# Rewrite of the interleaving plan for the fox prompt and paged sample attention, with the transposed-probability copies divided between two engines

A Trainium2 kernel in raw Bass, reviewed for correctness before it was run.

## The reference

~~~python
import jax, jax.numpy as jnp
from jax import lax
import numpy as np
D_MODEL = 1024
BATCH = 1
SEQ = 1024
DEPTH = 1
DEC_BATCH = 8
DEC_SEQ = 8
PAST_LEN = 1024
PAGE_SIZE = 128
D_MIX = D_MODEL
HEAD_DIM = 64
H_GLA = (3 * D_MIX) // (8 * HEAD_DIM)
GLA_DK = HEAD_DIM // 2
GLA_DV = HEAD_DIM
GLA_LR = 16
GLA_GATE_NORM = 16.0
GLA_CHUNK = 64
GLA_W = H_GLA * GLA_DV
POOL_WIDTH = D_MIX // 4
POOL_WINDOWS = (2, 4, 8, 16)
POOL_GROUP = POOL_WIDTH // 4
POOL_HIST = 16 - 1
H_FOX = (3 * D_MIX) // (8 * HEAD_DIM)
FOX_W = H_FOX * HEAD_DIM
Q_BLOCK = 128
N_META = 16
EPS = 1e-6
SPLIT_SIZES = (H_GLA * GLA_DK, H_GLA * GLA_DK, GLA_W, GLA_LR, GLA_W,
               POOL_WIDTH, POOL_WIDTH,
               FOX_W, FOX_W, FOX_W, H_FOX, FOX_W)
D_IN = sum(SPLIT_SIZES)
SPLIT_IDX = tuple(sum(SPLIT_SIZES[:i + 1]) for i in range(len(SPLIT_SIZES) - 1))
kernel_name = "hymba_gla_pool_fox_step"
def rmsnorm(x, g):
    xf = x.astype(jnp.float32)
    y = xf * lax.rsqrt(jnp.mean(xf * xf, axis=-1, keepdims=True) + EPS)
    return (y * g.astype(jnp.float32)).astype(x.dtype)
def mixer_inputs(h, pre, wi, w_up, b_gate, bf):
    B, T, _ = h.shape
    (gq, gk, gv, glr, gg, pv, pg, fq, fk, fv, ff, fg) = jnp.split(rmsnorm(h, pre) @ wi, SPLIT_IDX, axis=-1)
    f32 = jnp.float32
    q = gq.reshape(B, T, H_GLA, GLA_DK).astype(f32) * (GLA_DK ** -0.5)
    k = gk.reshape(B, T, H_GLA, GLA_DK).astype(f32)
    v = gv.reshape(B, T, H_GLA, GLA_DV).astype(f32)
    g = (jax.nn.log_sigmoid((glr @ w_up + b_gate).astype(f32)) / GLA_GATE_NORM).reshape(B, T, H_GLA, GLA_DK)
    fq = fq.reshape(B, T, H_FOX, HEAD_DIM)
    fk = fk.reshape(B, T, H_FOX, HEAD_DIM)
    fv = fv.reshape(B, T, H_FOX, HEAD_DIM)
    logf = jax.nn.log_sigmoid((ff + bf).astype(f32))
    return q, k, v, g, gg, pv, pg, fq, fk, fv, logf, fg
def gla_chunked(q, k, v, g, s0):
    B, T, H, _ = q.shape
    dv = v.shape[-1]
    c = GLA_CHUNK if T % GLA_CHUNK == 0 else T
    n = T // c
    def chunks(a):
        return a.reshape(B, n, c, H, a.shape[-1]).transpose(1, 0, 3, 2, 4)
    causal = jnp.tril(jnp.ones((c, c), dtype=bool))
    def step(s, inp):
        qc, kc, vc, gc = inp
        b = jnp.cumsum(gc, axis=2)
        qe = qc * jnp.exp(b)
        ke = kc * jnp.exp(-b)
        a = jnp.where(causal, jnp.einsum('bhtk,bhsk->bhts', qe, ke), 0.0)
        o = jnp.einsum('bhts,bhsv->bhtv', a, vc) + jnp.einsum('bhtk,bhkv->bhtv', qe, s)
        b_end = b[:, :, -1:, :]
        s_new = (jnp.exp(b_end[:, :, 0, :])[..., None] * s
                 + jnp.einsum('bhsk,bhsv->bhkv', kc * jnp.exp(b_end - b), vc))
        return s_new, o
    s, o = lax.scan(step, s0.astype(jnp.float32), (chunks(q), chunks(k), chunks(v), chunks(g)))
    return o.transpose(1, 0, 3, 2, 4).reshape(B, T, H, dv), s
def pool_mix(v, hist, pos0, pw, ps):
    B, T, C = v.shape
    P = POOL_HIST
    ext = jnp.concatenate([hist.astype(jnp.float32), v.astype(jnp.float32)], axis=1)
    c = jnp.concatenate([jnp.zeros((B, 1, C), jnp.float32), jnp.cumsum(ext, axis=1)], axis=1)
    end = c[:, P + 1:P + 1 + T]
    pos = pos0 + jnp.arange(T)
    means = []
    for gi, w in enumerate(POOL_WINDOWS):
        sl = slice(gi * POOL_GROUP, (gi + 1) * POOL_GROUP)
        cnt = jnp.minimum(pos + 1, w).astype(jnp.float32)[None, :, None]
        means.append((end[..., sl] - c[:, P + 1 - w:P + 1 - w + T, sl]) / cnt)
    d = (jnp.concatenate(means, axis=-1) - v.astype(jnp.float32)).reshape(B, T, 4, POOL_GROUP)
    y = jnp.einsum('btgc,gcd->btgd', d, pw.astype(jnp.float32)).reshape(B, T, C) * ps.astype(jnp.float32)
    return y, ext[:, -P:].astype(v.dtype)
def fox_attend(q, fq, pq, k, v, fk, pk):
    s = jnp.einsum('bqhd,bkhd->bhqk', q, k).astype(jnp.float32) * (HEAD_DIM ** -0.5)
    s = s + jnp.swapaxes(fq, 1, 2)[..., :, None] - jnp.swapaxes(fk, 1, 2)[..., None, :]
    s = jnp.where(pq[:, None] >= pk[None, :], s, -jnp.inf)
    p = jax.nn.softmax(s, axis=-1)
    return jnp.einsum('bhqk,bkhd->bqhd', p.astype(v.dtype), v)
def fox_prompt(q, k, v, F):
    B, L, H, d = q.shape
    pos = jnp.arange(L)
    m = slice(0, N_META)
    o_meta = fox_attend(q[:, m], F[:, m], pos[m], k[:, m], v[:, m], F[:, m], pos[m])
    T = L - N_META
    n_blk = T // Q_BLOCK
    def blocks(a):
        return jnp.swapaxes(a[:, N_META:].reshape((B, n_blk, Q_BLOCK) + a.shape[2:]), 0, 1)
    pq = pos[N_META:].reshape(n_blk, Q_BLOCK)
    o_real = lax.map(lambda blk: fox_attend(blk[0], blk[1], blk[2], k, v, F, pos), (blocks(q), blocks(F), pq))
    o_real = jnp.swapaxes(o_real, 0, 1).reshape(B, T, H, d)
    return jnp.concatenate([o_meta, o_real], axis=1)
def mixer_output(h, o_gla, gg, o_pool, pg, o_fox, fg, gla_g, wo, post):
    B, T, _ = h.shape
    dt = h.dtype
    o_gla = rmsnorm(o_gla, gla_g).reshape(B, T, GLA_W).astype(dt)
    y = jnp.concatenate([o_gla * jax.nn.silu(gg),
                         o_pool.astype(dt) * jax.nn.silu(pg),
                         o_fox.reshape(B, T, FOX_W).astype(dt) * jax.nn.silu(fg)], axis=-1) @ wo
    return h + rmsnorm(y, post)
def prompt_layer(h, pre, wi, w_up, b_gate, gla_g, pw, ps, bf, wo, post):
    B = h.shape[0]
    q, k, v, g, gg, pv, pg, fq, fk, fv, logf, fg = mixer_inputs(h, pre, wi, w_up, b_gate, bf)
    m = slice(0, N_META)
    r = slice(N_META, None)
    s0 = jnp.zeros((B, H_GLA, GLA_DK, GLA_DV), jnp.float32)
    o_m, s_m = gla_chunked(q[:, m], k[:, m], v[:, m], g[:, m], s0)
    o_r, s_gla = gla_chunked(q[:, r], k[:, r], v[:, r], g[:, r], s_m)
    o_gla = jnp.concatenate([o_m, o_r], axis=1)
    o_pool, hist = pool_mix(pv, jnp.zeros((B, POOL_HIST, POOL_WIDTH), pv.dtype), 0, pw, ps)
    o_fox = fox_prompt(fq, fk, fv, jnp.cumsum(logf, axis=1))
    h = mixer_output(h, o_gla, gg, o_pool, pg, o_fox, fg, gla_g, wo, post)
    return h, fk, fv, logf, s_gla, hist
def sample_layer(h, k_pages, v_pages, lf_pages, page_table, s_gla, hist, pre, wi, w_up, b_gate, gla_g, pw, ps, bf, wo, post):
    B, T, _ = h.shape
    q, k, v, g, gg, pv, pg, fq, fk, fv, logf, fg = mixer_inputs(h, pre, wi, w_up, b_gate, bf)
    past = page_table.shape[1] * k_pages.shape[1]
    o_gla, s_new = gla_chunked(q, k, v, g, s_gla)
    o_pool, hist_new = pool_mix(pv, hist, past, pw, ps)
    kp = k_pages[page_table].reshape(B, past, H_FOX, HEAD_DIM)
    vp = v_pages[page_table].reshape(B, past, H_FOX, HEAD_DIM)
    lp = lf_pages[page_table].reshape(B, past, H_FOX).astype(jnp.float32)
    F = jnp.cumsum(jnp.concatenate([lp, logf], axis=1), axis=1)
    keys = jnp.concatenate([kp.astype(fk.dtype), fk], axis=1)
    vals = jnp.concatenate([vp.astype(fv.dtype), fv], axis=1)
    pos = jnp.arange(past + T)
    o_fox = fox_attend(fq, F[:, past:], pos[past:], keys, vals, F, pos)
    h = mixer_output(h, o_gla, gg, o_pool, pg, o_fox, fg, gla_g, wo, post)
    return h, fk, fv, logf, s_new, hist_new
def setup_inputs(seed: int = 0) -> dict:
    key = jax.random.key(seed)
    ks = jax.random.split(key, 24)
    n_pages = PAST_LEN // PAGE_SIZE
    n_used = DEC_BATCH * n_pages
    n_phys = (n_used * 5) // 4
    nrm = jax.random.normal
    page_table = jax.random.permutation(ks[0], n_phys)[:n_used].reshape(DEC_BATCH, n_pages).astype(jnp.int32)
    fox_bias_base = jnp.linspace(1.0, 4.0, H_FOX)[None, :]
    return {
        "x_prompt": nrm(ks[1], (BATCH, SEQ, D_MODEL), jnp.float32),
        "x_sample": nrm(ks[2], (DEC_BATCH, DEC_SEQ, D_MODEL), jnp.float32),
        "cache_fox_k": nrm(ks[3], (DEPTH, n_phys, PAGE_SIZE, H_FOX, HEAD_DIM), jnp.float32),
        "cache_fox_v": nrm(ks[4], (DEPTH, n_phys, PAGE_SIZE, H_FOX, HEAD_DIM), jnp.float32),
        "cache_fox_logf": jax.nn.log_sigmoid(2.0 + 0.5 * nrm(ks[5], (DEPTH, n_phys, PAGE_SIZE, H_FOX), jnp.float32)),
        "state_gla": 0.5 * nrm(ks[6], (DEPTH, DEC_BATCH, H_GLA, GLA_DK, GLA_DV), jnp.float32),
        "state_pool": nrm(ks[7], (DEPTH, DEC_BATCH, POOL_HIST, POOL_WIDTH), jnp.float32),
        "page_table": page_table,
        "meta_tokens": nrm(ks[8], (N_META, D_MODEL), jnp.float32),
        "norm_pre": 1.0 + 0.05 * nrm(ks[9], (DEPTH, D_MODEL), jnp.float32),
        "norm_post": 1.0 + 0.05 * nrm(ks[10], (DEPTH, D_MODEL), jnp.float32),
        "w_in": nrm(ks[11], (DEPTH, D_MODEL, D_IN), jnp.float32) * D_MODEL ** -0.5,
        "gla_w_up": nrm(ks[12], (DEPTH, GLA_LR, H_GLA * GLA_DK), jnp.float32) * GLA_LR ** -0.5,
        "gla_b_gate": 0.1 * nrm(ks[13], (DEPTH, H_GLA * GLA_DK), jnp.float32),
        "gla_norm": 1.0 + 0.05 * nrm(ks[14], (DEPTH, GLA_DV), jnp.float32),
        "pool_w": nrm(ks[15], (DEPTH, 4, POOL_GROUP, POOL_GROUP), jnp.float32) * POOL_GROUP ** -0.5,
        "pool_scale": 1.0 + 0.1 * nrm(ks[16], (DEPTH, POOL_WIDTH), jnp.float32),
        "fox_b_f": fox_bias_base + 0.3 * nrm(ks[17], (DEPTH, H_FOX), jnp.float32),
        "w_out": nrm(ks[18], (DEPTH, D_MIX, D_MODEL), jnp.float32) * D_MIX ** -0.5,
    }
def reference(x_prompt, x_sample, cache_fox_k, cache_fox_v, cache_fox_logf, state_gla, state_pool, page_table,
              meta_tokens, norm_pre, norm_post, w_in, gla_w_up, gla_b_gate, gla_norm, pool_w, pool_scale,
              fox_b_f, w_out):
    B, _, D = x_prompt.shape
    meta = jnp.broadcast_to(meta_tokens.astype(x_prompt.dtype)[None], (B, N_META, D))
    h_p = jnp.concatenate([meta, x_prompt], axis=1)
    h_s = x_sample
    kp_l, vp_l, lfp_l, sgp_l, spp_l = [], [], [], [], []
    ks_l, vs_l, lfs_l, sgs_l, sps_l = [], [], [], [], []
    for l in range(DEPTH):
        w = (norm_pre[l], w_in[l], gla_w_up[l], gla_b_gate[l], gla_norm[l], pool_w[l], pool_scale[l],
             fox_b_f[l], w_out[l], norm_post[l])
        h_p, kp, vp, lfp, sgp, spp = prompt_layer(h_p, *w)
        h_s, ks, vs, lfs, sgs, sps = sample_layer(h_s, cache_fox_k[l], cache_fox_v[l], cache_fox_logf[l],
                                                  page_table, state_gla[l], state_pool[l], *w)
        kp_l.append(kp); vp_l.append(vp); lfp_l.append(lfp); sgp_l.append(sgp); spp_l.append(spp)
        ks_l.append(ks); vs_l.append(vs); lfs_l.append(lfs); sgs_l.append(sgs); sps_l.append(sps)
    return (h_p[:, N_META:], h_s,
            jnp.stack(kp_l), jnp.stack(vp_l), jnp.stack(lfp_l), jnp.stack(sgp_l), jnp.stack(spp_l),
            jnp.stack(ks_l), jnp.stack(vs_l), jnp.stack(lfs_l), jnp.stack(sgs_l), jnp.stack(sps_l))
_drawn_inputs = setup_inputs
def setup_inputs(seed=0):
    import zlib
    import numpy as np
    out = dict(_drawn_inputs(seed))
    spreads = {}
    factors = {'cache_fox_logf': 3.956}
    for name, (base, spread) in spreads.items():
        noise = np.random.default_rng([zlib.crc32(name.encode()), seed]).standard_normal(out[name].shape)
        drawn = base * np.exp(spread * noise) if base else spread * noise
        out[name] = __import__('jax').numpy.asarray(drawn.astype(out[name].dtype))
    for name, factor in factors.items():
        out[name] = (out[name] * factor).astype(out[name].dtype)
    return out
~~~

## The kernel before

This version passed the check below.

Parts that the change does not touch are left out, as marked.

~~~python
from contextlib import ExitStack
import concourse.bass as bass
from concourse import mybir
F32 = mybir.dt.float32
F32R = mybir.dt.float32r
BF16 = mybir.dt.bfloat16
I32 = mybir.dt.int32
ALU = mybir.AluOpType
ACT = mybir.ActivationFunctionType
AX = mybir.AxisListType
P = 128
D = 1024
KT = D // P
SEQ, NMETA = 1024, 16
NB, TS = 8, 8
LP = NMETA + SEQ
NS = NB * TS
NT = LP + NS
TH = NT // 3
NTILE = SEQ // P
H, HD = 6, 64
DK, DV = 32, 64
LR = 16
PAGE, NPAGE = 128, 8
PAST = PAGE * NPAGE
HIST = 15
CH = 64
NCH = SEQ // CH
EPS = 1e-6
GATE = 1.0 / 16.0
NEG = -1e30
SLOT = 384
W_GQ, W_GK, W_GV, W_LR, W_GG = 0, 192, 384, 768, 784
W_PV, W_PG, W_FQ, W_FK, W_FV, W_FF, W_FG = 1168, 1424, 1680, 2064, 2448, 2832, 2838
CHUNKS = [[(W_LR, 0, LR), (W_FF, LR, H)]]
# ... lines 36 to 42 left out
CHUNKS += [[(W_PG + P * i, 0, P)] for i in range(2)]
CHUNKS += [[(W_FG + P * i, 0, P)] for i in range(3)]
CHUNKS += [[(W_FQ + 2 * P, 0, P)]]
C_LF, C_GV, C_PV, C_GKA, C_GQA, C_QKB = 0, 1, 4, 6, 7, 8
C_FK, C_FV, C_GG, C_PG, C_FG = 9, 14, 17, 20, 22
NCHUNK = len(CHUNKS)
C_FQ = [12, 13, NCHUNK - 1]
GATES = list(range(C_GG, C_FG + 3))
GBLOCKS = [(NMETA + P * j, P) for j in range(NTILE)] + [(LP, NS), (0, NMETA)]
PIECES = [(NMETA, SLOT), (NMETA + SLOT, SLOT), (NMETA + 2 * SLOT, NT - NMETA - 2 * SLOT)]
def side_jobs():
    s = {c: [] for c in range(NCHUNK)}
    s[1] = [("gate", g, t) for g in range(2) for t in range(3)]
    s[6] = []
    s[4] = [("v_rows", b) for b in range(10)] + [("hist",), ("pool_last", 0), ("logf_rows",), ("page_prefix",)]
    s[5] = [("pool_last", 1)] + [("pool", 0, i) for i in range(3)]
    s[6] += [("pool", 1, i) for i in range(3)]
    s[8] = [("kd_rows", i) for i in range(5)] + [("state", 0)]
    gla = [("sample_q",)]
    for j in range(NTILE):
        if j:
            gla += [("out", j - 1)]
        gla += [("scores", j), ("state", 2 * j + 1), ("state", 2 * j + 2)]
    gla += [("sample_scores",), ("out", 7), ("sample_out",), ("sample_state", 0), ("sample_state", 1)]
    for c in range(4):
        s[9 + c] = gla[len(gla) * c // 4:len(gla) * (c + 1) // 4]
    s[13] = [("meansq", i, q) for i in range(3) for q in range(3)]
    s[14] = [("k_rows", t) for t in range(9)]
    s[16] = [("fv_rows", t) for t in range(10)]
    return s
STEPS = {1: (1, 10), 4: (2, 24), 5: (17, 24), 6: (14, 24), 8: (12, 24), 13: (8, 20), 14: (12, 24), 16: (6, 24)}
SIDE = side_jobs()
def p1_chunks(j):
    m = NMETA + P * (j + 1)
    n = -(-m // 512)
    edges = [(m * i // n + 15) // 16 * 16 for i in range(n)] + [m]
    return list(zip(edges[:-1], edges[1:]))
QUARTER = 256
QUARTERS = [(p, q) for p in range(3) for q in range(4)]
P1_UNITS = [(j, c) for j in range(NTILE) for c in range(len(p1_chunks(j)))]
def score_width(j):
    return NMETA + P * (j + 1)
def turn_units(p, q):
    return [(p, q, s) for s in range(q + 2)]
SAMPLE_THIRDS = [(0, 344), (344, 688), (688, 1024)]
def sample_bunches():
    bunches = []
    for b in range(NB):
        keys = [("R", ("page_kT", b, i, p), 0.45) for i in range(2) for p in range(3)]
        scores = [("R", ("s_scores", b, i), 0.6) for i in range(3)]
        turns = [("R", ("s_probsT", b - 1, 0), 0.45), ("R", ("s_probsT", b - 1, 1), 0.55)] if b else []
        attend = [("R", ("s_attend", b - 1), 2.0)] if b else []
        loads = [("L", (b + 1, i), 0.0) for i in range(3)] if 1 <= b < NB - 1 else []
        back = [("R", ("s_outT", b - 2), 0.2)] if b > 1 else []
        bunches.append(back + keys[:2] + turns[:1])
        bunches.append(keys[2:4] + turns[1:])
        bunches.append(keys[4:])
        bunches.append(attend + loads[:1] + scores[:1])
        bunches.append(loads[1:] + scores[1:])
    last = NB - 1
    bunches.append([("R", ("s_outT", last - 1), 0.2), ("R", ("s_probsT", last, 0), 0.5), ("R", ("s_probsT", last, 1), 0.6)])
    return bunches + [[("R", ("s_attend", last), 2.0)], [("R", ("s_outT", last), 0.2)]]
def plan():
    steps, late = [], []
    def scored(p, q):
        return [(p, j, c) for j, c in P1_UNITS if j // 2 == q]
    def score(p, j, c):
        c0, c1 = p1_chunks(j)[c]
        items = [("S", ("P1", p, j, c))]
        if c + 1 == len(p1_chunks(j)):
            items.append(("N", (p, j)))
            late.append(("M", (p, j)))
        return items, (c1 - c0) / 450 + 0.2
    for u in scored(0, 0):
        items, cost = score(*u)
        steps.append((items, cost, 0.0))
    ends, behind = 0, None
    def last_values(unit):
        return [("V", unit), ("R", ("sum",) + unit[:2])]
    for n_q, (p, q) in enumerate(QUARTERS):
        if (p, q) == (2, 2):
            ends = len(steps) + 1
        steps.append((late, 0.0, 2.0))
        late = []
        if behind:
            steps.append((last_values(behind), 1.0, 0.0))
        ahead = scored(*QUARTERS[n_q + 1]) if n_q + 1 < len(QUARTERS) else []
        units = turn_units(p, q)
        behind = None
        first = 2 if q == 3 else 0
        for n, unit in enumerate(units):
            now, cost = [("S", ("T",) + unit)], 1.0 if n <= q else 0.4
            if n == 0:
                now.append(("I", (p, q)))
            turn, late = late, []
            shares = [-(-len(ahead) * max(0, n + m - first) // max(1, len(units) - 1 - first)) for m in range(2)]
            for u in ahead[shares[0]:shares[1]]:
                items, c = score(*u)
                now += items
                cost += c
            now += turn
            if behind:
                now.append(("V", behind))
                cost += 1.2
            behind = unit
            steps.append((now, cost, 0.0))
    steps.append((last_values(behind), 1.0, 0.0))
    assert not late
    samples = sample_bunches()
    whole = sum(c for _, c, _ in steps[:ends])
    given, spent, all_samples = 0, 0.0, sum(c for some in samples for _, _, c in some)
    order, done = [], 0.0
    for n, (items, cost, least) in enumerate(steps):
        order += items
        done += cost
        here = 0.0
        while n >= 2 and given < len(samples) and (
                here < least or n + 1 >= ends or spent + sum(c for _, _, c in samples[given]) / 2 < all_samples * done / whole):
            for kind, key, c in samples[given]:
                order.append((kind, key))
                spent += c
                here += c
            given += 1
        order += [(kind, key) for at, kind, key in TAIL if at == n - ends]
    assert given == len(samples)
    for n, t in enumerate(PROJ):
        if n >= 2:
            order.append(("Y", ("proj", t)))
        if n:
            order.append(("E", ("proj", PROJ[n - 1])))
        order.append(("S", ("proj", t)))
    return order + [("E", ("proj", PROJ[-1]))]
PROJ = [NTILE] + list(range(NTILE))
TAIL = [(2, "W", 0), (3, "W", 1), (3, "X", 0), (6, "X", 1), (6, "W", 2), (6, "Y", ("proj", PROJ[0])), (7, "W", 3), (7, "X", 2),
        (7, "Y", ("proj", PROJ[1])), (8, "X", 3), (8, "W", 4), (9, "X", 4), (9, "W", 5), (10, "X", 5), (10, "W", 6),
        (11, "X", 6), (11, "W", 7), (11, "X", 7)]
EARLY_VALUES = 19
PLAN = plan()
RING = [k for c in range(NCHUNK) for k in SIDE[c]] + [k for t, k in PLAN if t == "R"]
RI = {k: i for i, k in enumerate(RING)}
NSIDE = sum(len(SIDE[c]) for c in range(NCHUNK))
SUSERS = [k for t, k in PLAN if t == "S"]
SF = {k: i for i, k in enumerate(SUSERS)}
def slot_of(user):
    return SF[user] % 2
P1S = [k for k in SUSERS if k[0] == "P1"]
TS_ = [k[1:] for k in SUSERS if k[0] == "T"]
TI = {k: i for i, k in enumerate(TS_)}
EXPS = [k for t, k in PLAN if t == "M"]
EI = {k: i for i, k in enumerate(EXPS)}
assert [k for t, k in PLAN if t == "N"] == EXPS and [k for t, k in PLAN if t == "I"] == QUARTERS
def build(nc, a, o):
    with ExitStack() as ctx:
        def sb(name, shape, dt=F32):
            return ctx.enter_context(nc.sbuf_tensor(name, shape, dt))
        def sem(name):
            return ctx.enter_context(nc.semaphore(name))
        YF = sb("YF", [P, 14 * NT])
        Y = YF[:, 0:8 * NT].rearrange("p (s t) -> p s t", t=NT)
        QK = YF[:, 8 * NT:14 * NT].rearrange("p (s t) -> p s t", t=NT)
        xrows = YF[:, 0:9 * D].rearrange("p (t n) -> p t n", n=D)
        VR = sb("VR", [P, 10, 384])
        ident = sb("ident", [P, P])
        identb = sb("identb", [P, P], BF16)
        causal = sb("causal", [P, CH])
        causal_s = sb("causal_s", [NS, NS])
        same_seq = sb("same_seq", [NS, NB])
        page_before = sb("page_before", [NS, NS])
        pmax = sb("pmax", [P, NTILE, 2, 3])
        nm = sb("nm", [P, NTILE, 2])
        smax = sb("smax", [96, 2, 3])
        mask_neg = sb("mask_neg", [P, P], BF16)
        pick_q = sb("pick_q", [TS, 96], BF16)
        mask_new = sb("mask_new", [TS, TS], BF16)
        block_mean = sb("block_mean", [P, P])
        pool_w = sb("pool_w", [P, 2, P])
        small = sb("small", [P, 44])
        gpre = small[:, 0:8]
        bgate = small[:, 8:10]
        gnorm = small[:, 10:11]
        pscale = small[:, 11:13]
# ... lines 224 to 240 left out
        PS = ctx.enter_context(nc.psum_tensor("PS", [P, 8, 512], F32))
        def stage(*tensors):
            with ExitStack() as s:
                return [s.enter_context(nc.sbuf_tensor(n, d, t)) for n, d, t in tensors]
# ... lines 245 to 259 left out
        GW = H * DK + 8
# ... lines 261 to 268 left out
        E = RA[:, :].rearrange("p (s t) -> p s t", t=NT)
# ... lines 270 to 282 left out
        HX = HIST + TS
# ... lines 284 to 305 left out
        nf_d = nc.dram_tensor("minus_F", [NB, H, PAST + TS], F32, kind="Internal").ap()
        nfp_d = nc.dram_tensor("minus_Fp", [H, LP], F32, kind="Internal").ap()
# ... lines 308 to 363 left out
        def ring_take(pe, key):
            n, free, before = place(key)
            if before:
                pe.wait_ge(free, before)
            elif RI[key] >= NSIDE and n >= 6:
                pe.wait_ge(ring_free[n - 6], (NSIDE + 7 - n) // 2)
            return bank(key)
# ... lines 371 to 377 left out
            eng.wait_ge(free, before + 1)
        def chunk_width(c):
            return 32 if c == C_LF else P
        def chunk_psum(c):
            return PS[:, 3 * (c % 2):3 * (c % 2) + 3, 0:TH]
        def thirds(ap):
            return ap.rearrange("p (a t) -> p a t", t=TH)
        def chunk_stored(eng, c):
            eng.wait_ge(in_free[c % 2], c // 2 + 1)
        def s_slot(user):
            n = slot_of(user)
            return PS[:, 2 * n:2 * n + 2, :].rearrange("p b t -> p (b t)")
        def s_head(user, i):
            return PS[:, 2 * slot_of(user) + i, :]
        def s_taken(pe, user):
            if SF[user] < 2:
                return
            last = SUSERS[SF[user] - 2]
            if last[0] == "P1":
                pe.wait_ge(p1_done, P1S.index(last) + 1)
            elif last[0] == "T":
                turned(pe, last[1:])
            else:
                s_emptied(pe, last)
        def s_emptied(eng, user):
            eng.wait_ge(s_free[slot_of(user)], PROJ.index(user[1]) // 2 + 1)
        def s_ready(eng, user):
            eng.wait_ge(s_full, SF[user] + 1)
        def head_rows(h):
            return slice(DK * (h % 4), DK * (h % 4) + DK)
        def group_rows(h):
            return slice(0, P) if h < 4 else slice(0, 64)
        def xcols(t):
            return [(0, P, NMETA + P * t)] if t < NTILE else [(0, NS, LP), (NS, NS + NMETA, 0)]
        def n_of(t):
            return P if t < NTILE else NS + NMETA
        def ycol(t):
            return NMETA + P * t if t < NTILE else LP
        def score_rows(j, i):
            rows, m = (rows_even, rows_odd)[j // 2 % 2], score_width(j)
            at = 2 * score_width(j - 1) if j % 2 else 0
            return rows[:, at + i * m:at + i * m + m]
        def exps_done(eng, p, j):
            eng.wait_ge(exp_done, 2 * EI[p, j] + 2)
        def by_act(unit):
            return unit[2] == 0
        def turned(eng, unit):
            same = [k for k in TS_[:TI[unit] + 1] if by_act(k) == by_act(unit)]
            eng.wait_ge(pt_act if by_act(unit) else pt_dve, len(same))
        def turn_ready(eng, unit):
            s_ready(eng, ("T",) + unit)
            if TI[unit] >= 3:
                eng.wait_ge(pv_done, TI[unit] - 2)
            m = 4 * QUARTER if unit[2] <= unit[1] else QUARTER
            return s_slot(("T",) + unit)[:, 0:m], PT[:, TI[unit] % 3, 0:m]
        def key_blocks(q, s):
            if s == q + 1:
                return [(2 * q + 1, [1])]
            return [(b, [0, 1]) for b in ((NTILE + 1, 0) if s == 0 else (2 * s - 1, 2 * s))]
        def y_quarter(p, q):
            return Y[:, 5 + p, NMETA + QUARTER * q:NMETA + QUARTER * q + QUARTER]
        def o_quarter():
            return PS[:, 4, 0:QUARTER]
        def cache_page(eng, cache, i):
            page = eng.value_load(ptab[0:1, i:i + 1], min_val=0, max_val=cache.shape[0] - 1)
            return cache[bass.ds(page, 1)].rearrange("a p n -> (a p) n")
        XORDER = [NTILE] + list(range(NTILE))
        def x_halves(i):
            t = XORDER[i]
            for half in range(2):
                ks = slice(4 * half, 4 * half + 4)
                src = PS[:, (6, 1)[i % 2] + half, :].rearrange("p (k t) -> p k t", t=P)
                yield 2 * i + half + 1, [(src[:, :, r0:r1], (slice(0, P), ks, slice(col, col + r1 - r0)))
                                         for r0, r1, col in xcols(t)]
        def x_low_done(eng, i):
            eng.wait_ge(xlo_done, 2 * (i + 1))
        def w_low(eng, c):
            eng.wait_ge(whi_done, c + 1)
            if c >= 2:
                eng.wait_ge(in_full, c - 1)
            m = chunk_width(c)
            low = wh[:, 0, :, 32:64] if c == C_LF else wl[:, c % 2, :, 0:m]
            eng.tensor_tensor(low, wr[:, c % 2, :, 0:m], wh[:, c % 2, :, 0:m].bitcast(F32),
                              ALU.subtract).then_inc(wlo_done, 1)
        block = ctx.enter_context(nc.Block())
        w_src = a["w_in"][0].rearrange("(k p) n -> p k n", p=P)
        W_COUNT = []
        for c in range(NCHUNK):
            W_COUNT.append((W_COUNT[c - 2] if c >= 2 else 0) + 16 * len(CHUNKS[c]))
        @block.sync
        def _(sp):
# ... lines 469 to 474 left out
            def load_w(c):
# ... lines 476 to 480 left out
                for col, at_, n in CHUNKS[c]:
                    sp.dma_start(wr[:, c % 2, :, at_:at_ + n], w_src[:, :, col:col + n]).then_inc(d_w[c % 2], 16)
            for i, t in enumerate(XORDER):
                load_x(t)
                if i == 1:
# ... lines 486 to 502 left out
            def outputs(c):
# ... lines 504 to 507 left out
                if c == 4:
# ... lines 509 to 518 left out
                    sp.wait_ge(d_nf, 16 * NB)
                    with nc.allow_non_contiguous_dma(reason="one value per head and sequence"):
                        sp.dma_start(f_last[:, :], nf_d[:, :, PAST - 1].rearrange("b h -> h b")).then_inc(d_fl, 16)
                if c == 6:
# ... lines 523 to 561 left out
                if c == 17:
                    dp, ds = (o["fox_v" + x].rearrange("z b t h d -> (z b t) (h d)") for x in "ps")
                    for t, (col, m) in enumerate(GBLOCKS):
                        drained(sp, ("fv_rows", t))
                        dst = ds if col == LP else dp[col:col + m]
                        sp.dma_start(dst, VR[0:m, t, :]).then_inc(d_out, 16)
            def store_rows(which, src, t, done):
                dp, ds = (o["fox_" + which + x].rearrange("z b t h d -> (z b t) (h d)") for x in "ps")
                if t < NTILE:
                    sp.dma_start(dp[P * t:P * t + P], src[:, t, :]).then_inc(done, 16)
                else:
                    sp.dma_start(dp[P * t:LP], src[0:NMETA, t, :]).then_inc(done, 16)
                    sp.dma_start(ds, src[NMETA:NMETA + NS, t, :]).then_inc(done, 16)
            for c in range(2, NCHUNK):
                load_w(c)
# ... lines 577 to 585 left out
            for b in range(NB):
                u = b % 2
                for g in range(NPAGE):
                    if b:
                        sp.wait_ge(ring_full, RI[("page_kT", b - 1, g // 4, 2)] + 1)
                    sp.dma_start(kpage[:, g, :], cache_page(sp, k_cache, NPAGE * b + g)).then_inc(d_k[g], 16)
                if b == 0:
# ... lines 593 to 595 left out
                if b >= 2:
                    sp.wait_ge(ring_full, RI[("s_probsT", b - 2, 1)] + 1)
                for h in range(H):
                    r = 32 * (h // 2) + TS * (h % 2)
                    sp.dma_start(sprob[r:r + TS, u, :],
                                 nf_d[b, h:h + 1, :].to_broadcast([TS, PAST + TS])).then_inc(d_bias[u], 16)
            wo_src = a["w_out"][0].rearrange("(k p) n -> k p n", p=P)
            drained(sp, ("s_attend", NB - 2))
            for k in range(KT):
                if k == 3:
                    sp.wait_ge(p1_done, len(P1_UNITS))
                elif k == 5:
                    drained(sp, ("s_attend", NB - 1))
                elif k == 6:
                    s_ready(sp, ("T", 2, 2, 3))
                elif k == 7:
                    sp.wait_ge(p1_done, len(P1S))
                sp.dma_start(wo_raw[k], wo_src[k]).then_inc(d_wo[k], 16)
            sp.dma_start(gpost[:, :], a["norm_post"][0:1, :].to_broadcast([P, D])).then_inc(d_post, 16)
            for n, t in enumerate(PROJ):
                m = P if t < NTILE else NS
                rows = slice(P * t, P * t + P)
# ... lines 618 to 622 left out
                for half in range(2):
                    cols = slice(D // 2 * half, D // 2 * half + D // 2)
                    sp.wait_ge(y_done, 2 * n + half + 1)
                    sp.dma_start(y[:, cols], zout[0:m, cols]).then_inc(d_y, 16)
            sp.wait_ge(d_y, 32 * len(PROJ))
            sp.wait_ge(d_k_out, 16 * 10)
            sp.wait_ge(d_state_out, 16 * NB)
# ... lines 630 to 632 left out
        def _(pool):
# ... lines 634 to 641 left out
            g.memset(w_up, 0.0).then_inc(wup_zero, 1)
            def keep(ap, pattern, base, mult, fill=0.0, op=ALU.is_ge, last=False):
                ins = g.affine_select(out=ap, in_=ap, compare_op=op, fill=fill, base=base, pattern=pattern,
                                      channel_multiplier=mult)
                if last:
                    ins.then_inc(consts_set, 1)
                else:
# ... lines 649 to 652 left out
            for m in (ident, identb):
                link(g.memset(m[:, :], 0.0))
                keep(m[:, :], [[-1, P]], 0, 1, 1.0, ALU.not_equal, last=m is identb)
            g.wait_ge(d_idx, 16)
            g.indirect_dma_start(QK[0:NS, 3, 0:PAGE * H], None,
                                 a["cache_fox_logf"][0].rearrange("g p h -> g (p h)"),
                                 bass.IndirectOffsetOnAxis(ap=pidx[:, 0:1], axis=0)).then_inc(d_lf, 16)
# ... lines 660 to 678 left out
            keep(causal[:, :], [[1, CH]], CH, -1)
            keep(causal[0:CH, :], [[1, CH]], 0, -1, last=True)
            link(g.memset(causal_s[:, :], 1.0))
            cs = causal_s[:, :].rearrange("p (b t) -> p b t", t=TS)
# ... lines 683 to 696 left out
            pq = pick_q[:, :].rearrange("p (h i q) -> p h i q", i=4, q=TS)[:, :, 0:2, :]
            keep(pq, [[0, 3], [0, 2], [1, TS]], 0, -1, 1.0, ALU.not_equal, last=True)
            v_cache = a["cache_fox_v"][0].rearrange("g p h d -> g p (h d)")
            def load_values(b, i):
                u = b % 2
                if b >= 2 and i == 0:
                    drained(g, ("s_attend", b - 2))
                for page in range(3 * i, min(3 * i + 3, NPAGE)):
                    g.dma_start(v_pages[u][:, page, :], cache_page(g, v_cache, NPAGE * b + page)).then_inc(d_v[u], 16)
# ... lines 706 to 728 left out
            for kind, key in PLAN:
                if kind == "L":
                    load_values(*key)
                elif kind == "N" and key == (1, NTILE - 1):
                    g.wait_ge(p1_done, 2 * len(P1_UNITS))
                    load_bias(2)
            for n_, t in enumerate(PROJ):
                g.wait_ge(yhi_done, n_ + 1)
                m = P if t < NTILE else NS
# ... lines 738 to 740 left out
        def _(act):
# ... lines 742 to 761 left out
            def x_high(i):
                for n_, parts in x_halves(i):
                    act.wait_ge(xt_full, n_)
                    for src, at in parts:
                        ins = act.activation(xh[at], src, ACT.Copy)
                    ins.then_inc(xhi_done, 1)
            def lf_high(t):
# ... lines 769 to 805 left out
            def drain(key):
# ... lines 807 to 859 left out
                elif kind == "meansq":
# ... lines 861 to 863 left out
                    act.activation(E[:, 3 + i, col:col + m], src[:, 0:m], ACT.Ln, bias=eps[:, :]).then_inc(freed(key), 1)
                elif kind == "k_rows" or (kind == "fv_rows" and key[1] % 2 == 0):
                    t = key[1]
                    dst = k_out if kind == "k_rows" else VR
# ... lines 868 to 872 left out
            def store(c):
                src = chunk_psum(c)
                done = in_free[c % 2]
                if c == C_LF:
                    act.wait_ge(in_full, c + 1)
                    lf_high(2)
                elif C_PV <= c < C_PV + 2:
# ... lines 880 to 882 left out
                    else:
                        act.wait_ge(pool_done, 1)
                    act.activation(thirds(pv), src, ACT.Copy).then_inc(done, 1)
                elif c == C_QKB:
                    act.wait_ge(in_full, c + 1)
                    act.activation(thirds(QK[0:64, 4, :]), src[64:P], ACT.Copy).then_inc(kb_moved, 1)
                elif C_FK <= c < C_FK + 3:
                    act.wait_ge(in_full, c + 1)
                    act.activation(thirds(QK[:, c - C_FK, :]), src, ACT.Copy).then_inc(done, 1)
                elif c in C_FQ:
                    act.wait_ge(in_full, c + 1)
                    if c == C_FQ[2]:
                        act.wait_ge(d_state_out, 16 * NB)
                    act.activation(thirds(QK[:, 3 + C_FQ.index(c), :]), src, ACT.Copy, scale=HD ** -0.5).then_inc(done, 1)
                elif c in GATES:
                    act.wait_ge(in_full, c + 1)
# ... lines 899 to 902 left out
                elif C_FV <= c < C_FV + 3:
                    act.wait_ge(in_full, c + 1)
                    if c == C_FV:
                        drained(act, ("sample_state", 0))
                        drained(act, ("sample_state", 1))
                    act.activation(thirds(Y[:, 5 + c - C_FV, :]), src, ACT.Copy).then_inc(done, 1)
            def extra(c):
                if c == 1:
# ... lines 911 to 942 left out
            for c in range(1, NCHUNK + 1):
# ... lines 944 to 950 left out
                extra(c - 1)
            def exps(p, j):
                act.wait_ge(nm_done, EI[p, j] + 1)
                if p:
# ... lines 955 to 958 left out
            def squares_out(user):
                t = user[1]
                n_ = PROJ.index(t)
                m = P if t < NTILE else NS
                s_ready(act, user)
# ... lines 964 to 969 left out
            def wo_high(k):
                if k == 0:
                    drained(act, ("s_attend", NB - 1))
                elif k == 6:
                    s_ready(act, ("T", 2, 2, 3))
                act.wait_ge(d_wo[k], 16)
                act.activation(woh[:, k, :], wo_raw[k], ACT.Copy).then_inc(wohi_done, 1)
            def y_high(n_):
                t = PROJ[n_]
                m = P if t < NTILE else NS
                if t < NTILE:
                    drained(act, ("sum", 2, t // 2))
                else:
                    drained(act, ("s_outT", NB - 1))
                if n_ >= 2:
                    s_ready(act, ("proj", PROJ[n_ - 2]))
                act.activation(yh[n_ % 2][:, :, 0:m], Y[:, :, ycol(t):ycol(t) + m], ACT.Copy).then_inc(yhi_done, 1)
            for kind, key in PLAN:
                if kind == "Y":
                    y_high(PROJ.index(key[1]))
                elif kind == "W":
                    wo_high(key)
                elif kind == "E":
                    squares_out(key)
                elif kind == "M":
                    exps(*key)
                elif kind == "S" and key[0] == "T" and by_act(key[1:]):
                    src, dst = turn_ready(act, key[1:])
                    act.activation(dst, src, ACT.Copy).then_inc(pt_act, 1)
                elif kind != "R":
                    continue
                elif key[0] == "page_kT":
                    _, b, i, p = key
                    src = ring_ready(act, key)
                    act.activation(kT[:, p, 512 * i:512 * i + 512], src, ACT.Copy).then_inc(freed(key), 1)
                elif key[0] == "s_scores" and key[2] == 2:
                    b = key[1]
                    act.wait_ge(smax_done, b + 1)
                    act.activation(sprob[:, b % 2, :], sprob[:, b % 2, :], ACT.Exp, bias=nmax[0:96, b % 2:b % 2 + 1],
                                   accum_out=rsum[0:96, b % 2:b % 2 + 1]).then_inc(sexp_done, 1)
                elif key[0] == "s_probsT":
                    _, b, part = key
                    u = b % 2
# ... lines 1013 to 1018 left out
        def _(dve):
# ... lines 1020 to 1044 left out
            def x_low(i):
                for n_, parts in x_halves(i):
                    dve.wait_ge(xhi_done, n_)
                    for src, at in parts:
                        ins = dve.tensor_tensor(xl[at], src, xh[at].bitcast(F32), ALU.subtract)
                    ins.then_inc(xlo_done, 1)
            def lf_rest(t):
# ... lines 1052 to 1055 left out
            def w_scale(c):
# ... lines 1057 to 1062 left out
                w = wr[:, c % 2, :, 0:m]
                dve.tensor_tensor(w, w, gpre[:, :, None].to_broadcast([P, KT, m]), ALU.mult).then_inc(wg_done, 1)
            x_scale(0)
            for i in range(9):
# ... lines 1067 to 1081 left out
            dve.wait_ge(wup_zero, 1)
            dve.tensor_reduce(w_up[:, H * DK:H * DK + H, None], ident[0:64, 0:64].rearrange("p (i r) -> p r i", r=32)[:, LR:LR + H, :],
                              AX.X, ALU.add).then_inc(wup_sel, 1)
            dve.wait_ge(wup_high, 1)
# ... lines 1086 to 1095 left out
            def drain(key):
# ... lines 1097 to 1132 left out
                elif kind == "sample_scores":
                    src = ring_ready(dve, key)
                    dve.tensor_tensor(aT[0:NS, 0, :, 0:NS], src[0:NS, 0:384].rearrange("p (h t) -> p h t", h=H),
                                      causal_s[:, None, :].to_broadcast([NS, H, NS]), ALU.mult).then_inc(freed(key), 1)
                    dve.tensor_tensor(kd_seq.rearrange("p h (b k) -> p h b k", b=NB),
                                      kd_rows[0:NS, 8, :].rearrange("p (h k) -> p h k", h=H)[:, :, None, :].to_broadcast(
# ... lines 1139 to 1161 left out
                elif kind == "sample_state":
                    j = key[1]
                    src = ring_ready(dve, key)
                    if j == 0:
                        dve.tensor_tensor(gstate_s, gstate_s, es.rearrange("p (h j) -> p j h", j=2)[
                            :, :, :, None].to_broadcast([P, 2, H, DV]), ALU.mult).then_inc(s0_scaled, 1)
                        dve.wait_ge(s0_scaled, 1)
                    part = gstate_s[:, j]
                    dve.tensor_tensor(part, part, src[:, 0:H * DV].rearrange("p (h v) -> p h v", h=H),
                                      ALU.add).then_inc(freed(key), 1)
            def store(c):
# ... lines 1173 to 1176 left out
                elif C_GV <= c < C_GV + 3:
                    dve.wait_ge(in_full, c + 1)
                    dve.tensor_copy(thirds(Y[:, c - C_GV, :]), src).then_inc(done, 1)
                elif c == C_GKA:
                    dve.wait_ge(in_full, c + 1)
                    dve.wait_ge(kd_exp, 2)
                    dve.tensor_tensor(thirds(E[:, 2, :]), thirds(E[:, 2, :]), src, ALU.mult)
                    dve.tensor_tensor(thirds(E[:, 4, :]), thirds(E[:, 4, :]), src, ALU.mult).then_inc(done, 1)
                elif c == C_GQA:
                    dve.wait_ge(in_full, c + 1)
                    dve.scalar_tensor_tensor(out=thirds(E[:, 0, :]), in0=src, scalar=DK ** -0.5,
                                             in1=thirds(E[:, 0, :]), op0=ALU.mult, op1=ALU.mult).then_inc(done, 1)
                elif c == C_QKB:
                    dve.wait_ge(in_full, c + 1)
# ... lines 1191 to 1194 left out
                    dve.scalar_tensor_tensor(out=thirds(E[0:64, 1, :]), in0=src[0:64], scalar=DK ** -0.5,
                                             in1=thirds(E[0:64, 1, :]), op0=ALU.mult, op1=ALU.mult).then_inc(done, 1)
                    dve.wait_ge(in_free[0], C_QKB // 2 + 1)
                    for x in (gstate[64:P, :, 1, :], q_heads[0][64:P, 4:H, :], q_heads[1][64:P, 4:H, :]):
# ... lines 1199 to 1206 left out
                elif c in GATES:
# ... lines 1208 to 1218 left out
                    else:
# ... lines 1220 to 1222 left out
                        ins = dve.tensor_copy(thirds(y), src)
                    ins.then_inc(done, 1)
                    link(dve.tensor_scalar(g, g, 1.0, None, ALU.add))
                    link(dve.reciprocal(g, g))
# ... lines 1227 to 1264 left out
            def extra(c):
# ... lines 1266 to 1298 left out
                if c == 4:
                    dve.wait_ge(consts_set, 3)
                    dve.tensor_scalar(ftmp[:, 0:LP], fcum[:, 0:LP], -1.0, None, ALU.mult).then_inc(negF_done, 1)
                if c == C_PV:
                    dve.wait_ge(consts_set, 4)
# ... lines 1304 to 1326 left out
            for c in range(1, NCHUNK + 1):
# ... lines 1328 to 1331 left out
                extra(c - 1)
            dve.wait_ge(gated, len(GATES))
            def sample_queries():
                dve.wait_ge(qdiag_zero, 1)
# ... lines 1336 to 1342 left out
            def row_max(user):
                _, p, j, c = user
                c0, c1 = p1_chunks(j)[c]
                if (j, c) == (0, 0):
                    dve.wait_ge(d_nfq if p else d_nfp, 32 * max(p, 1))
                    dve.wait_ge(pmax_low, 1)
                s_ready(dve, user)
# ... lines 1350 to 1354 left out
            def tile_max(p, j):
                dve.wait_ge(p1_done, P1S.index(("P1", p, j, len(p1_chunks(j)) - 1)) + 1)
                if p:
                    exps_done(dve, p - 1, j)
                dve.tensor_reduce(nm[:, j, :, None], pmax[:, j, :, :], AX.X, ALU.max, negate=True).then_inc(nm_done, 1)
            def inverse(p, q):
                exps_done(dve, p, 2 * q + 1)
                if p:
                    dve.wait_ge(ring_full, RI["sum", p - 1, q] + 1)
                two = slice(2 * q, 2 * q + 2)
                dve.reciprocal(row_inv[:, two, :], row_sum[:, two, :]).then_inc(inv_done, 1)
# ... lines 1366 to 1389 left out
            for kind, key in PLAN:
# ... lines 1391 to 1417 left out
                elif key[0] == "s_scores":
# ... lines 1419 to 1426 left out
                    dve.tensor_tensor_reduce(sprob[:, u, c0:c1], src[0:96, 0:c1 - c0], sprob[:, u, c0:c1], 1.0, -3e38,
                                             ALU.add, ALU.max, smax[:, u, i:i + 1]).then_inc(freed(key), 1)
                    if i == 2:
                        for k in range(3):
# ... lines 1431 to 1451 left out
        def _(pe):
# ... lines 1453 to 1681 left out
            for c in range(2, NCHUNK):
                project_in(c)
            def page_kT(key):
                _, b, i, p = key
                out = ring_take(pe, key)
# ... lines 1687 to 1740 left out
            def top_scores(user):
# ... lines 1742 to 1758 left out
                ins.then_inc(s_full, 1)
            def turn(user):
                _, p, q, s = user
                s_taken(pe, user)
# ... lines 1763 to 1774 left out
                ins.then_inc(s_full, 1)
            def attend(unit):
                p, q, s = unit
                n_q = QUARTERS.index((p, q))
                if s == 0 and n_q:
                    pe.wait_ge(o_free, n_q)
                turned(pe, unit)
                pt = PT[:, TI[unit] % 3, :]
# ... lines 1783 to 1841 left out
INPUTS = ["x_prompt", "x_sample", "cache_fox_k", "cache_fox_v", "cache_fox_logf", "state_gla", "state_pool",
          "page_table", "meta_tokens", "norm_pre", "norm_post", "w_in", "gla_w_up", "gla_b_gate", "gla_norm",
          "pool_w", "pool_scale", "fox_b_f", "w_out"]
OUTPUTS = [("y_p", (1, SEQ, D)), ("y_s", (NB, TS, D)), ("fox_kp", (1, 1, LP, H, HD)), ("fox_vp", (1, 1, LP, H, HD)),
# ... lines 1846 to 1848 left out
def kernel(**inputs):
# ... lines 1850 to 1854 left out
    for name in INPUTS:
        x = np.ascontiguousarray(inputs[name])
        arrays[f"in_{name}_dram"] = x
        a[name] = nc.dram_tensor(f"in_{name}_dram", x.shape, mybir.dt.from_np(x.dtype), kind="ExternalInput").ap()
    for name, shape in OUTPUTS:
        o[name] = nc.dram_tensor(f"out_{name}_dram", shape, F32, kind="ExternalOutput").ap()
# ... lines 1861 to 1864 left out
~~~

## The change

The change replaces the cost-weighted scheduler in `plan()` with a fixed layout by quarter. The prompt quarters from `n_q` = 2 on carry set shares of the eight decode sequences' work: key transposes and probability transposes spread between a quarter's turn units, products and scores at its start. The output-projection preparation in `TAIL` is tied to named turn units instead of step offsets. `by_act` now alternates the PSUM-to-`PT` copies between ScalarE and VectorE, so that consecutive turns within a quarter drain on different engines.

~~~diff
--- before.py
+++ after.py
@@ -84,99 +84,79 @@
     return NMETA + P * (j + 1)
 def turn_units(p, q):
     return [(p, q, s) for s in range(q + 2)]
 SAMPLE_THIRDS = [(0, 344), (344, 688), (688, 1024)]
-def sample_bunches():
-    bunches = []
-    for b in range(NB):
-        keys = [("R", ("page_kT", b, i, p), 0.45) for i in range(2) for p in range(3)]
-        scores = [("R", ("s_scores", b, i), 0.6) for i in range(3)]
-        turns = [("R", ("s_probsT", b - 1, 0), 0.45), ("R", ("s_probsT", b - 1, 1), 0.55)] if b else []
-        attend = [("R", ("s_attend", b - 1), 2.0)] if b else []
-        loads = [("L", (b + 1, i), 0.0) for i in range(3)] if 1 <= b < NB - 1 else []
-        back = [("R", ("s_outT", b - 2), 0.2)] if b > 1 else []
-        bunches.append(back + keys[:2] + turns[:1])
-        bunches.append(keys[2:4] + turns[1:])
-        bunches.append(keys[4:])
-        bunches.append(attend + loads[:1] + scores[:1])
-        bunches.append(loads[1:] + scores[1:])
-    last = NB - 1
-    bunches.append([("R", ("s_outT", last - 1), 0.2), ("R", ("s_probsT", last, 0), 0.5), ("R", ("s_probsT", last, 1), 0.6)])
-    return bunches + [[("R", ("s_attend", last), 2.0)], [("R", ("s_outT", last), 0.2)]]
+def sample_keys(b):
+    return [("R", ("page_kT", b, i, p)) for i in range(2) for p in range(3)]
+def sample_turns(b):
+    return [("R", ("s_probsT", b, 0)), ("R", ("s_probsT", b, 1))]
+def sample_products(b):
+    items = [("R", ("s_attend", b - 1))] if b else []
+    items += [("L", (b + 1, i)) for i in range(3)] if 1 <= b < NB - 1 else []
+    return items + ([("R", ("s_scores", b, i)) for i in range(3)] if b < NB else [])
 def plan():
-    steps, late = [], []
+    order = []
     def scored(p, q):
         return [(p, j, c) for j, c in P1_UNITS if j // 2 == q]
     def score(p, j, c):
-        c0, c1 = p1_chunks(j)[c]
-        items = [("S", ("P1", p, j, c))]
-        if c + 1 == len(p1_chunks(j)):
-            items.append(("N", (p, j)))
-            late.append(("M", (p, j)))
-        return items, (c1 - c0) / 450 + 0.2
-    for u in scored(0, 0):
-        items, cost = score(*u)
-        steps.append((items, cost, 0.0))
-    ends, behind = 0, None
-    def last_values(unit):
-        return [("V", unit), ("R", ("sum",) + unit[:2])]
+        if c + 1 < len(p1_chunks(j)):
+            return [("S", ("P1", p, j, c))], []
+        return [("S", ("P1", p, j, c)), ("N", (p, j))], [("M", (p, j))]
+    first = sample_keys(0)
+    late = []
+    for n, u in enumerate(scored(0, 0)):
+        items, exps = score(*u)
+        order += items + first[3 * n:3 * n + 3]
+        late += exps
+    behind = None
     for n_q, (p, q) in enumerate(QUARTERS):
-        if (p, q) == (2, 2):
-            ends = len(steps) + 1
-        steps.append((late, 0.0, 2.0))
+        order += late
         late = []
+        if 2 <= n_q <= NB + 2:
+            order += sample_products(n_q - 2)
         if behind:
-            steps.append((last_values(behind), 1.0, 0.0))
+            order += [("V", behind), ("R", ("sum",) + behind[:2])]
+        behind = None
         ahead = scored(*QUARTERS[n_q + 1]) if n_q + 1 < len(QUARTERS) else []
         units = turn_units(p, q)
-        behind = None
-        first = 2 if q == 3 else 0
+        turns = sample_keys(n_q - 1) if 2 <= n_q <= NB else []
+        if 3 <= n_q <= NB + 2:
+            turns[2:2] = sample_turns(n_q - 3)[:1]
+            turns[5:5] = sample_turns(n_q - 3)[1:]
+        if n_q >= 4:
+            turns += [("R", ("s_outT", n_q - 4))] if n_q - 4 < NB else []
+        after = 2 if q == 3 else 0
+        rooms = max(1, len(units) - 1 - after)
         for n, unit in enumerate(units):
-            now, cost = [("S", ("T",) + unit)], 1.0 if n <= q else 0.4
+            order.append(("S", ("T",) + unit))
             if n == 0:
-                now.append(("I", (p, q)))
-            turn, late = late, []
-            shares = [-(-len(ahead) * max(0, n + m - first) // max(1, len(units) - 1 - first)) for m in range(2)]
-            for u in ahead[shares[0]:shares[1]]:
-                items, c = score(*u)
-                now += items
-                cost += c
-            now += turn
+                order.append(("I", (p, q)))
+            exps, late = late, []
+            upto = [-(-len(ahead) * max(0, n + m - after) // rooms) for m in range(2)]
+            for u in ahead[upto[0]:upto[1]]:
+                items, more = score(*u)
+                order += items
+                late += more
+            order += exps
             if behind:
-                now.append(("V", behind))
-                cost += 1.2
+                order.append(("V", behind))
             behind = unit
-            steps.append((now, cost, 0.0))
-    steps.append((last_values(behind), 1.0, 0.0))
+            order += turns[len(turns) * n // len(units):len(turns) * (n + 1) // len(units)]
+            order += TAIL.get(unit, [])
     assert not late
-    samples = sample_bunches()
-    whole = sum(c for _, c, _ in steps[:ends])
-    given, spent, all_samples = 0, 0.0, sum(c for some in samples for _, _, c in some)
-    order, done = [], 0.0
-    for n, (items, cost, least) in enumerate(steps):
-        order += items
-        done += cost
-        here = 0.0
-        while n >= 2 and given < len(samples) and (
-                here < least or n + 1 >= ends or spent + sum(c for _, _, c in samples[given]) / 2 < all_samples * done / whole):
-            for kind, key, c in samples[given]:
-                order.append((kind, key))
-                spent += c
-                here += c
-            given += 1
-        order += [(kind, key) for at, kind, key in TAIL if at == n - ends]
-    assert given == len(samples)
+    order += [("V", behind), ("R", ("sum",) + behind[:2])]
     for n, t in enumerate(PROJ):
         if n >= 2:
             order.append(("Y", ("proj", t)))
         if n:
             order.append(("E", ("proj", PROJ[n - 1])))
         order.append(("S", ("proj", t)))
     return order + [("E", ("proj", PROJ[-1]))]
 PROJ = [NTILE] + list(range(NTILE))
-TAIL = [(2, "W", 0), (3, "W", 1), (3, "X", 0), (6, "X", 1), (6, "W", 2), (6, "Y", ("proj", PROJ[0])), (7, "W", 3), (7, "X", 2),
-        (7, "Y", ("proj", PROJ[1])), (8, "X", 3), (8, "W", 4), (9, "X", 4), (9, "W", 5), (10, "X", 5), (10, "W", 6),
-        (11, "X", 6), (11, "W", 7), (11, "X", 7)]
+SAMPLE, FIRST = ("proj", PROJ[0]), ("proj", PROJ[1])
+TAIL = {(2, 2, 1): [("W", 0)], (2, 2, 2): [("X", 0), ("W", 1)], (2, 2, 3): [("X", 1), ("W", 2), ("Y", SAMPLE)],
+        (2, 3, 0): [("X", 2), ("W", 3), ("Y", FIRST)], (2, 3, 1): [("X", 3), ("W", 4)], (2, 3, 2): [("X", 4), ("W", 5)],
+        (2, 3, 3): [("X", 5), ("W", 6)], (2, 3, 4): [("X", 6), ("W", 7), ("X", 7)]}
 EARLY_VALUES = 19
 PLAN = plan()
 RING = [k for c in range(NCHUNK) for k in SIDE[c]] + [k for t, k in PLAN if t == "R"]
 RI = {k: i for i, k in enumerate(RING)}
@@ -419,9 +399,9 @@
             return rows[:, at + i * m:at + i * m + m]
         def exps_done(eng, p, j):
             eng.wait_ge(exp_done, 2 * EI[p, j] + 2)
         def by_act(unit):
-            return unit[2] == 0
+            return unit[2] % 2 == 0
         def turned(eng, unit):
             same = [k for k in TS_[:TI[unit] + 1] if by_act(k) == by_act(unit)]
             eng.wait_ge(pt_act if by_act(unit) else pt_dve, len(same))
         def turn_ready(eng, unit):
~~~

## The check

The check is the build for the chip, then a run in the instruction-level simulator with its race detector on. The run must end, and the outputs must be finite and agree with the reference within bounds. The ways it can end:

A. it passes
B. a data race: two accesses to the same memory (SBUF, PSUM or DRAM) that nothing orders, a PSUM bank conflict among them
C. a semaphore race: a wait that different increments can meet, or an increment or clear that is not ordered with a wait and can change what the wait sees
D. deadlock or hang: instructions wait on each other for ever, whether the build finds the cycle, the simulator stops, or the run times out
E. NaN or inf turns up in an output or on the way
F. wrong values: finite, but they differ from the reference by more than the check allows
G. a read of memory that was never written or still holds another tile's data, or an access out of bounds
H. the build refuses the kernel: no space, an operand or instruction that the hardware rules do not allow, or a check of the builder such as low-precision accumulation
I. the chip stops the program with an error

## The review, before the run

`PLAN` is the program order of GpSimd, ScalarE, VectorE and PE in this phase: each one walks it and runs its own entries. The engines run in parallel and meet only through semaphores (the Trainium skill, "The Big Picture"). So no entry may wait for a result that comes only behind that wait, on its own engine or through a cycle of waits; placing every entry after the entries whose results it waits for rules out such a cycle among them.

**Sample chain, the greatest risk.** For sequence b the data flows `page_kT` → `s_scores` → exp → `s_probsT` → `s_attend` → `s_outT`. The old bunches kept this order: turns of b-1 came before `attend` of b-1. The new positions by `n_q` are:
- `sample_keys(n_q - 1)` puts keys b at quarter b+1, with b = 0 before the loop. This is safe.
- `sample_products(n_q - 2)` opens the quarter. Scores b come at b+2, after keys b. This is safe.
- The same call gives `("s_attend", b - 1)`, so attend b opens quarter b+3.
- `sample_turns(n_q - 3)` puts turns b inside quarter b+3, after that opening.

At `n_q` = 3 the order is therefore `s_attend 0`, `L (2, 0..2)`, `s_scores 1`, then `V (0,2,3)`, `sum`, `T(0,3,0)` and so on. The eight `turns` entries are cut at 0, 1, 3, 4, 6, 8. That puts `s_probsT(0,0)` after `T(0,3,1)` and `s_probsT(0,1)` after `T(0,3,3)`.

The PE body of `s_attend` is not shown. It multiplies probabilities that `s_probsT` transposes into PSUM and another engine copies out, so it must wait for that copy. PE would then wait for a drain of work that it issues only later in its own stream. No other engine can supply that increment. The same inversion holds for every b; the turns are one quarter late.

**Projection tail, an independent check.** `("Y", SAMPLE)` stands at `TAIL[(2, 2, 3)]`. For `t == NTILE`, `y_high` runs `drained(act, ("s_outT", NB - 1))`. `s_outT 7` comes at `n_q` = 11, and the slice `1*n//5 : 1*(n+1)//5` puts it after `T(2,3,4)`.

ScalarE would stop at Y before it copies `T(2,3,0)`, which `by_act` assigns to it. PE would stop at `V (2,3,0)` in `turned(pe, unit)`, and could not reach `s_outT 7`. This second cycle rests only on visible code and closes even if the first does not. One quarter earlier for turns and `s_outT` would cure both.

**`PT` and the S slots.** `turn_ready` waits `pv_done >= TI - 2` before reusing one of three `PT` slots, whichever engine wrote it last. `turned` counts `pt_act` and `pt_dve` through the same `by_act`, so parity changes both sides together. `s_taken` follows `SUSERS[SF - 2]` and adapts to the new order. This is safe as far as shown.

**Scores, exps, quarters.** `N` and `M` come out in the same order, `I` follows `QUARTERS`, and `late` is empty at the end, so the assertions hold. `scored(0, 0)` has two units and takes all six first keys. In (2,2), five P1 units over three rooms are cut at 2, 4, 5, and `M (2,7)` lands in the unit n = 3 step, before Y.

**Loads and weights.** `L (b, i)` follows `s_attend b-2` in the list. `W 0` follows `s_attend 7`, and the waits for `wo_raw` 6 and 7 name units rather than offsets. Pool's `N (1, 7)` wait precedes the bias that quarter (2,0) needs.

**Numerics, shapes, memory.** No operand, tile or instruction form changes, so new NaN, bounds or build trouble is unlikely. Nothing found frees a buffer early; the waits are too strict for the order, not too weak.

Least trust: `sample_turns(n_q - 3)` beside `sample_products(n_q - 2)`, then `s_outT` against `("Y", SAMPLE)`.

Chances: A 3%, B 2%, C 1%, D 91%, E 0.5%, F 1%, G 0.5%, H 1%, I 0%.

Forecast: D.

## The result

The version failed with a data race.

~~~text
PsumBankConflict: PSUM bank conflict (core 0): Activation READ(PS) and the earlier PE WRITE(PS) both use PSUM bank 5, partitions 0-31, and nothing orders them: the earlier instruction is PE instruction #2476 and engine Activation is only synchronized with PE instructions through #2466. Two engines may not access one 2048-byte PSUM bank within the same 32-partition quadrant at the same time, reads included and whether or not their bytes overlap (here partitions 0-127 on PE and 0-127 on Activation): the bank is one single-ported RAM per partition and the hardware does not arbitrate. On trn2 the NEFF runs to completion and NRT reports TRAINIUM_NC_ERROR_TYPE_PSUM_COLLISION (NRT_EXEC_COMPLETED_WITH_ERR, code 1004), a colliding read can return corrupted data and a colliding Activation or DVE write is mostly dropped; measured for every pairing of a PE write, an Activation read or write and a DVE read or write in one block, clean across quadrants and across banks. Order the two with a semaphore wait, or put them on different banks. (neuron-cc's scheduler fences such pairs, in a pass concourse does not run; Tile serializes the accesses to each PSUM bank.)
Prior Instruction I-7186 :  PE Matmult wait:S[d_k3]>=16 out=[dt.float32@PS_set+2944:[[4096, 128], [1, 128]]] in=[dt.float32@ident_set:[[128, 128], [1, 128]], dt.float32@kpage_set+1152:[[3072, 128], [1, 128]]] start_tensor_calc=True stop_tensor_calc=True is_transpose=True tile_size=(128, 128) tile_position=(0, 0)  update:S[ring_full]++1
Current Instruction I-2838 : ACT Activation wait:S[d_state_out]>=128 out=[dt.float32@YF_set+14352:[[15456, 128], [1, 1104]]] in=[dt.float32@PS_set+1536:[[4096, 128], [512, 3], [1, 368]], 0, 0.125, 0] func=ActivationFunctionType.Copy  update:S[in_free1]++1
~~~

## The repair

A later version passed the same check. Against the failing version:

~~~diff
--- before.py
+++ after.py
@@ -95,41 +95,41 @@
     return items + ([("R", ("s_scores", b, i)) for i in range(3)] if b < NB else [])
 def plan():
     order = []
     def scored(p, q):
         return [(p, j, c) for j, c in P1_UNITS if j // 2 == q]
     def score(p, j, c):
         if c + 1 < len(p1_chunks(j)):
             return [("S", ("P1", p, j, c))], []
         return [("S", ("P1", p, j, c)), ("N", (p, j))], [("M", (p, j))]
-    first = sample_keys(0)
     late = []
-    for n, u in enumerate(scored(0, 0)):
+    for u in scored(0, 0):
         items, exps = score(*u)
-        order += items + first[3 * n:3 * n + 3]
+        order += items
         late += exps
+    order += sample_keys(0)
     behind = None
     for n_q, (p, q) in enumerate(QUARTERS):
         order += late
         late = []
         if 2 <= n_q <= NB + 2:
             order += sample_products(n_q - 2)
         if behind:
             order += [("V", behind), ("R", ("sum",) + behind[:2])]
         behind = None
         ahead = scored(*QUARTERS[n_q + 1]) if n_q + 1 < len(QUARTERS) else []
         units = turn_units(p, q)
         turns = sample_keys(n_q - 1) if 2 <= n_q <= NB else []
+        if 2 <= n_q <= NB + 1:
+            turns[3:3] = sample_turns(n_q - 2)[:1]
+            turns[6:6] = sample_turns(n_q - 2)[1:]
         if 3 <= n_q <= NB + 2:
-            turns[2:2] = sample_turns(n_q - 3)[:1]
-            turns[5:5] = sample_turns(n_q - 3)[1:]
-        if n_q >= 4:
-            turns += [("R", ("s_outT", n_q - 4))] if n_q - 4 < NB else []
+            turns.insert(0, ("R", ("s_outT", n_q - 3)))
         after = 2 if q == 3 else 0
         rooms = max(1, len(units) - 1 - after)
         for n, unit in enumerate(units):
             order.append(("S", ("T",) + unit))
             if n == 0:
                 order.append(("I", (p, q)))
             exps, late = late, []
             upto = [-(-len(ahead) * max(0, n + m - after) // rooms) for m in range(2)]
             for u in ahead[upto[0]:upto[1]]:
~~~

## Which parts matter

Each of these was run through the same check:

- only the part of the repair at lines 104 to 110 (from `first = sample_keys(0)`) of the failing version: deadlocked ("DeadlockException: Deadlock detected! / simulate(): machine quiescent with 8 timeline(s) still parked — deadlock: /   core 0 I-1739: parked on SemWait { wait: SyncWait { sync_type: semaphore, id: 178, ant_name: Some("ring3_free2"), wait_mode: sem_ge_imm, wait_value: Some(6), wait_reg: None }, receive_overhead_ns: 8 }")
- only the part of the repair at lines 122 to 126 (from `if 3 <= n_q <= NB + 2:`) of the failing version: failed with a data race, as before

## Why

**The fault.** Two new lines put decode key transposes between the first two prompt score units:

`for n, u in enumerate(scored(0, 0)):`
`order += items + first[3 * n:3 * n + 3]`

`scored(0, 0)` holds two units, j = 0 and j = 1, with one chunk each. PE's order therefore becomes P1(0,0,0), three `page_kT` keys of sequence 0, P1(0,1,0), then three more keys. The old plan released samples only under `while n >= 2`, after both score units.

**The bank.** The last projection chunk is c = NCHUNK - 1 = 25. `chunk_psum` gives it `3 * (c % 2)`, so banks 3 to 5. ScalarE reads it in `store(c)`, and for `c == C_FQ[2]` it first runs `act.wait_ge(d_state_out, 16 * NB)`. That is the message's `d_state_out>=128`, with PS offset 1536 = 3 × 512 and `in_free1`. The wait can make this read late.

PE's write is at 2944 = 5 × 512 + 384, so bank 5, column 384. Its source is `kpage` offset 1152 = 3 × 384, page 3 at p = 0, under `d_k3 >= 16`. It is therefore the last transpose of `("page_kT", 0, 0, 0)`, the first ring user after the side jobs.

`ring_take` does not hold that key back. It either waits for an earlier user (`before`) or, under `n >= 6`, for the side jobs' banks. The n in `ring_free[n - 6]` reads as a bank number. Bank 5 falls outside that test, and its first ring user should have no `before` count (`place` is left out). ScalarE's `in_full` wait orders it after chunk 25's matmuls, but no wait orders the later transposes after ScalarE's read. Hence "only synchronized with PE instructions through #2466" against #2476.

**Why the old order was safe.** P1(0,1,0) takes S slot 1, banks 2 and 3, and bank 3 belongs to chunk 25. PE has to wait for `in_free[1]` before writing there. `s_taken` returns at once for the first two users, so that wait must be in left-out lines; this is inference. Once PE has passed it, bank 5 is free as well. The new order used bank 5 before that point.

**The repair.** `order += sample_keys(0)` after the loop puts the keys behind both score units again, as in the old plan. The runs decide: this part alone removes the race and exposes a deadlock, while the other part alone still races. It cures the race, since the accesses become ordered. It does so through list position, however, and `ring_take` still has no wait of its own for bank 5's first ring user. A `chunk_stored(pe, NCHUNK - 1)` before the first bank 5 ring user would state the dependency directly (not run).

**The second fault.** The other hunk moves `sample_turns` and `s_outT` one quarter earlier and has nothing to do with the race. In the failing order `s_attend 0` opens quarter 3, and `s_probsT(0, 0)` stands later in that quarter.

Counted after the side jobs, ring keys 0 to 5 are keys of sequence 0, 6 is a sum, 7 to 9 are scores, 10 is a sum, 11 to 16 are keys, and 17 is `s_attend 0`. If three banks are used in turn, key 17 is the sixth in place 2. The parked wait `ring3_free2` for 6 is then a wait for `s_attend 0` to be drained. That fits PE stopping at `s_attend 0` for probabilities whose transposes it issues later.

**Not settled.** The bodies of `place`, `s_attend` and `top_scores` are left out. No run separates the `s_probsT` cycle from the one through `("Y", SAMPLE)` and `s_outT 7`. The repair leaves `by_act` and `TAIL` alone, and the repaired version passes with both.

## On a chip

It could do harm, depending on timing. The Trainium skill's PSUM page says that a PE write and a ScalarE read in one bank and quadrant at once raise a collision error and can return wrong data. By the same address arithmetic, pages 0 to 2 would write columns 0 to 383 of bank 5, over the 368 query columns ScalarE has yet to copy, so even without a same-cycle collision the query values could be lost.

## The review in hindsight

The review chose D. The deadlock was real but stood later: the run with only the key move applied did deadlock, and the advice "One quarter earlier for turns and `s_outT` would cure both" matches the repair's second hunk. The race comes at the very start of the plan, before quarter 3.

The step that stopped short is "`scored(0, 0)` has two units and takes all six first keys." The sentence is true, but the review did not go on to ask which banks the keys take while the last chunk is still being drained. "Nothing found frees a buffer early; the waits are too strict for the order, not too weak" then closed the question without a bank count.

The visible code gave the warning. `s_slot` takes banks 0 to 3, `o_quarter` takes bank 4, and `ring_take` tests `n >= 6`, which implies ring places below 6; bank 5 is what remains. `chunk_psum` gives chunk 25 banks 3 to 5, and its `store` sits behind `d_state_out`. The old `n >= 2` guard, which the change deleted, kept the plan's sample work behind both score units.

## What to carry to other kernels

When a schedule is rewritten, list the PSUM banks that change owner between phases, and find for each the wait that holds the new owner's first write until the old reader is done. A first-use path that skips its wait may be relying on program order, so moving one instruction ahead of a neighbour can remove the only protection. Judge by whole banks, since two engines in one bank and quadrant at the same time collide even at disjoint columns. A deadlock found later in the order does not rule out a race before it.
